# A change to a kernel

A Trainium2 kernel in Tile. Each change is traced through the code before it is run; then its result is given, and at the end why.

## The inputs

From the reference program:

~~~python
D_MODEL = 1024
BATCH = 1
SEQ = 512
DEPTH = 1
MIX_WIDTH = D_MODEL
ATTN_WIDTH = MIX_WIDTH // 2
LRU_WIDTH = MIX_WIDTH - ATTN_WIDTH
DIFF_HEAD_DIM = 64
DIFF_V_DIM = 2 * DIFF_HEAD_DIM
N_DIFF_HEADS = ATTN_WIDTH // DIFF_V_DIM
ROPE_DIM = DIFF_HEAD_DIM // 4
ROPE_THETA = 500000.0
Q_BLOCK = 128
LRU_BLOCKS = 8
LRU_BLOCK_WIDTH = LRU_WIDTH // LRU_BLOCKS
CONV_WIDTH = 4
CONV_PAD = (2, 1)
LRU_C = 8.0
N_DIRS = 2
N_KEYS = 128
N_EXPERTS = N_KEYS * N_KEYS
PEER_HEADS = 8
PEER_TOPK = 16
DIM_KEY = 128
HALF_KEY = DIM_KEY // 2
PEER_BLOCK = 128
PLE_DIM = 256
POS_OFFSET_MAX = 1024
EPS = 1e-6
Q_COLS = N_DIFF_HEADS * 2 * DIFF_HEAD_DIM
K_COLS = N_DIFF_HEADS * 2 * DIFF_HEAD_DIM
V_COLS = N_DIFF_HEADS * DIFF_V_DIM
IN_COLS = Q_COLS + K_COLS + V_COLS + 2 * LRU_WIDTH
kernel_name = "hybrid_diffattn_rglru_peer_encoder"
~~~

The reference program's inputs, by name, type and shape:

~~~text
x: float32 [1, 512, 1024]
p: float32 [1, 1, 512, 256]
positions: int32 [1, 512]
norm_mix_g: float32 [1, 1024]
w_in: float32 [1, 1024, 2560]
lambda_q1: float32 [1, 64]
lambda_k1: float32 [1, 64]
lambda_q2: float32 [1, 64]
lambda_k2: float32 [1, 64]
diff_norm_g: float32 [1, 128]
conv_w: float32 [1, 4, 512]
conv_b: float32 [1, 512]
lru_wa: float32 [1, 2, 8, 64, 64]
lru_ba: float32 [1, 2, 512]
lru_wx: float32 [1, 2, 8, 64, 64]
lru_bx: float32 [1, 2, 512]
lru_lambda: float32 [1, 2, 512]
lru_norm_g: float32 [1, 512]
w_out: float32 [1, 1024, 1024]
norm_ffn_g: float32 [1, 1024]
peer_wq: float32 [1, 1024, 1024]
peer_keys1: float32 [1, 128, 64]
peer_keys2: float32 [1, 128, 64]
peer_u: float32 [1, 16384, 1024]
peer_v: float32 [1, 16384, 1024]
norm_ple_g: float32 [1, 1024]
ple_w_gate: float32 [1, 1024, 1024]
ple_w_proj: float32 [1, 256, 1024]
final_norm_g: float32 [1024]
~~~

## The kernel

This version passes the check below. Parts that the changes do not touch are left out, as marked.

~~~python
import math
from contextlib import ExitStack
import numpy as np
import concourse.bass as bass
import concourse.tile as tile
from concourse import mybir
from concourse.masks import make_identity
from concourse._compat import with_exitstack
F32 = mybir.dt.float32
R = mybir.dt.float32r
BF = mybir.dt.bfloat16
I32 = mybir.dt.int32
U32 = mybir.dt.uint32
AF = mybir.ActivationFunctionType
ALU = mybir.AluOpType
AX = mybir.AxisListType
PSUM = bass.MemoryType.PSUM
P = 128
D = 1024
DK = D // P
T = 512
NT = T // P
EPS = 1e-6
HEADS = 8
K = 16
ROPE_THETA = 500000.0
LAMBDA_INIT = 0.8 - 0.6 * math.exp(-0.3 * 0)
NEG = -3.0e38
ND_U, ND_V = 3, 3
TB = 16
GBUFS = 4
BG_U, BG_V, SIDE = 4.0, 0.9, 0.9
C_MIX, C_FFN, C_PLE, C_CW, C_CB, C_BA, C_BX, C_LAM, C_LNG, C_DNG = 0, 8, 16, 24, 40, 44, 52, 60, 68, 72
N_VEC = 73
ROW_LEN = [K // (a + 1) for a in range(K)]
ROW_START = [sum(ROW_LEN[:a]) for a in range(K)]
NCAND = sum(ROW_LEN)
@with_exitstack
def trunk(ctx, tc, x, xT, pT, pos, w_lru, w_qkv, w_out, w_q, keys, wab, w_gate, w_proj,
          vec, row, ut, u, v, out, dbg=None):
    nc = tc.nc
    const = ctx.enter_context(tc.tile_pool(name="const", bufs=1))
    ident = const.tile([P, P], F32, name="ident")
    make_identity(nc, ident)
    ones = const.tile([P, P], F32, name="ones")
    nc.gpsimd.memset(ones, 1.0)
    vc = const.tile([P, N_VEC], F32, name="vc")
    nc.scalar.dma_start(vc, vec)
    warm = const.tile([P, 1], F32, name="warm")
    nc.scalar.activation(warm, ones[:, 0:1], AF.Sqrt)
    dng = const.tile([P, 1], F32, name="dng")
    nc.vector.tensor_scalar(dng, vc[:, C_DNG:C_DNG + 1], 1.0 - LAMBDA_INIT, None, op0=ALU.mult)
    h = const.tile([P, NT, D], F32, name="h")
    rstd = const.tile([P, 4, NT], F32, name="rstd")
    iota = const.tile([P, P], F32, name="iota")
    nc.gpsimd.iota(iota, pattern=[[1, P]], base=0, channel_multiplier=0, allow_small_or_imprecise_dtypes=True)
    iob = const.tile([P, K], BF, name="iob")
    nc.vector.tensor_copy(iob, iota[:, 0:K])
    starts = const.tile([P, K], BF, name="starts")
    dstart = const.tile([P, K], BF, name="dstart")
    for a in range(K):
        nc.gpsimd.memset(starts[:, a:a + 1], float(ROW_START[a]))
        nc.gpsimd.memset(dstart[:, a:a + 1], float(ROW_START[a] - (ROW_START[a - 1] if a else 0)))
    def col(c):
        return vc[:, c:c + 1]
    def split(src, hi, lo, scale=None):
        nc.scalar.activation(hi, src, AF.Copy, scale=1.0 if scale is None else scale)
        if scale is None:
            return nc.vector.tensor_sub(lo, src, hi.bitcast(F32))
        else:
            return nc.vector.scalar_tensor_tensor(lo, src, scale, hi.bitcast(F32), op0=ALU.mult, op1=ALU.subtract)
    def mm3(ps, lh, ll, rh, rl, first, last):
        nc.tensor.matmul(ps, lhsT=lh, rhs=rh, start=first, stop=False)
        nc.tensor.matmul(ps, lhsT=lh, rhs=rl, start=False, stop=False)
        nc.tensor.matmul(ps, lhsT=ll, rhs=rh, start=False, stop=last)
    def rsqrt_mean(dst, ss, n):
        nc.vector.tensor_scalar(dst, ss, 1.0 / n, EPS, op0=ALU.mult, op1=ALU.add)
        nc.scalar.activation(dst, dst, AF.Sqrt)
        nc.vector.reciprocal(dst, dst)
    def bcast_rows(pool, ps, cols):
        for i, c in enumerate(cols):
            dg = pool.tile([P, P], F32, tag="diag", name="dg", bufs=2)
            nc.vector.tensor_scalar(dg, ident, c, None, op0=ALU.mult)
            nc.tensor.matmul(ps[:, i * P:(i + 1) * P], lhsT=ones, rhs=dg, start=True, stop=True)
    with ExitStack() as st:
        res = st.enter_context(tc.tile_pool(name="res", bufs=1))
        wk = st.enter_context(tc.tile_pool(name="wk", bufs=2))
        tr = st.enter_context(tc.tile_pool(name="tr", bufs=2, space=PSUM))
        rc = st.enter_context(tc.tile_pool(name="rc", bufs=2, space=PSUM))
        sm_ = ExitStack()
        mm = sm_.enter_context(tc.tile_pool(name="mm", bufs=4, space=PSUM))
        qk = res.tile([P, NT, D], F32, name="qk")
        vh = res.tile([P, NT, T], R, name="vh")
        vl = res.tile([P, NT, T], R, name="vl")
        sq8 = res.tile([P, 64], F32, name="sq8")
        uc = res.tile([P, 4, T], F32, name="uc")
        gz = res.tile([P, 4, T], F32, name="gz")
        s1 = ExitStack()
        ga = s1.enter_context(tc.tile_pool(name="ga", bufs=1))
        gates = ga.tile([P, 16, T], F32, name="gates")
        av = ga.tile([P, 8, T], F32, name="av")
        sx = ExitStack()
        ra = sx.enter_context(tc.tile_pool(name="ra", bufs=1, side="right"))
        wr = sx.enter_context(tc.tile_pool(name="wr", bufs=2, side="right"))
        xgh = ra.tile([P, DK, T], R, name="xgh")
        xgl = ra.tile([P, DK, T], R, name="xgl")
        def lru_w(ct):
            w = wr.tile([P, DK, P], F32, tag="w", name="w", bufs=3)
            nc.sync.dma_start(w, w_lru[ct])
            wh = wr.tile([P, DK, P], R, tag="wh", name="wh")
            wl = wr.tile([P, DK, P], R, tag="wl", name="wl")
            split(w, wh, wl)
            return wh, wl
        def x_load(k2):
            xr = wr.tile([P, 2, T], F32, tag="w", name="xr", bufs=3)
            nc.sync.dma_start(xr, xT[2 * k2 * P:2 * (k2 + 1) * P, :].rearrange("(k p) t -> p k t", p=P))
            for kk in range(2):
                k = 2 * k2 + kk
                split(xr[:, kk, :], xgh[:, k, :], xgl[:, k, :], scale=col(C_MIX + k))
        x_load(0)
        wnext = lru_w(0)
        for k2 in range(1, 4):
            x_load(k2)
        def x_norm():
            for t in range(NT):
                nc.sync.dma_start(h[:, t, :], x[t * P:(t + 1) * P, :])
                nc.scalar.activation(gates[:, 12:14, :].rearrange("p a b -> p (a b)"), h[:, t, :], AF.Square,
                                     accum_out=rstd[:, 3, t:t + 1])
            rsqrt_mean(rstd[:, 0, :], rstd[:, 3, :], D)
        rb = ra.tile([P, T], F32, name="rb")
        sp = res.tile([P, 8], F32, name="sp")
        spz = res.tile([P, 8], F32, name="spz")
        spw = res.tile([P, 8], F32, name="spw")
        ncl = res.tile([P, 2, 8], F32, name="ncl")
        lam = res.tile([P, 4], F32, name="lam")
        sin = res.tile([P, NT, 8], F32, name="sin")
        cos = res.tile([P, NT, 8], F32, name="cos")
        def rates():
            lam8 = vc[:, C_LAM:C_LAM + 8]
            nc.vector.scalar_tensor_tensor(sp, lam8, -1.0, lam8, op0=ALU.mult, op1=ALU.min)
            nc.scalar.activation(spz, sp, AF.Exp)
            nc.vector.tensor_scalar(spw, spz, 2.0, None, op0=ALU.add)
            nc.vector.reciprocal(spw, spw)
            nc.vector.tensor_mul(spz, spz, spw)
            nc.vector.tensor_mul(spw, spz, spz)
            nc.vector.memset(sp, 1.0 / 21.0)
            for n in range(19, -1, -2):
                nc.vector.tensor_mul(sp, sp, spw)
                nc.vector.tensor_scalar(sp, sp, 1.0 / n, None, op0=ALU.add)
            nc.vector.tensor_mul(sp, sp, spz)
            nc.vector.tensor_scalar(spz, lam8, -1.0, 0.0, op0=ALU.mult, op1=ALU.max)
            nc.vector.scalar_tensor_tensor(sp, sp, 2.0, spz, op0=ALU.mult, op1=ALU.add)
            nc.vector.tensor_scalar(ncl[:, 0, :], sp, -8.0, None, op0=ALU.mult)
            nc.vector.tensor_scalar(ncl[:, 1, :], sp, 8.0, None, op0=ALU.mult)
            lamv = wk.tile([P, 4, 64], F32, name="lamv", bufs=1)
            nc.sync.dma_start(lamv, row[:, 0:256].to_broadcast([P, 256]).rearrange("p (a b) -> p a b", a=4))
# ... lines 157 to 162 left out
        def rotary():
            posi = wk.tile([P, NT], I32, name="posi", bufs=1)
            nc.sync.dma_start(posi, pos)
            posf = wk.tile([P, NT], F32, name="posf", bufs=1)
            nc.vector.tensor_copy(posf, posi)
            invf = wk.tile([P, 8], F32, name="invf", bufs=1)
            for i in range(8):
                nc.gpsimd.memset(invf[:, i:i + 1], float(np.float32(ROPE_THETA ** (-2.0 * i / 16.0))))
            ang = wk.tile([P, NT, 8], F32, name="ang", bufs=1)
            nc.vector.tensor_tensor(ang, posf[:, :, None].to_broadcast([P, NT, 8]),
                                    invf[:, None, :].to_broadcast([P, NT, 8]), op=ALU.mult)
            rnd = wk.tile([P, NT, 8], F32, name="rnd", bufs=1)
# ... lines 175 to 189 left out
        for ct in range(8):
# ... lines 191 to 195 left out
            ps = mm.tile([P, T], F32, tag="mm", name="ps")
            for k in range(DK):
                mm3(ps, wh[:, k, :], wl[:, k, :], xgh[:, k, :], xgl[:, k, :], k == 0, k == DK - 1)
            if ct == 0:
                psr = tr.tile([P, T], F32, tag="tr", name="psr")
                bcast_rows(wk, psr, [rstd[:, 0, t:t + 1] for t in range(NT)])
                nc.scalar.copy(rb, psr)
            if ct < 4:
                wa = wr.tile([P, 4, P], F32, tag="wa", name="wa")
                nc.sync.dma_start(wa, wab[ct])
                wah = wr.tile([P, 4, P], R, tag="wah", name="wah")
                wal = wr.tile([P, 4, P], R, tag="wal", name="wal")
                split(wa, wah, wal)
                up = wr.tile([P, T + 4], F32, tag="up", name="up", bufs=1)
# ... lines 210 to 216 left out
                uh = wr.tile([P, T], R, tag="uh", name="uh", bufs=1)
                ul = wr.tile([P, T], R, tag="ul", name="ul", bufs=1)
                split(uc[:, ct, :], uh, ul)
                for da in range(4):
                    i = da * 4 + ct
                    psg = rc.tile([P, T], F32, tag=("ro", "po")[da % 2], name="psg", bufs=1)
# ... lines 223 to 232 left out
        def recurrence():
# ... lines 234 to 236 left out
            for dc in range(8):
# ... lines 238 to 240 left out
                tmp = wk.tile([P, T], F32, tag="tmp", name="tmp")
# ... lines 242 to 260 left out
        for blk in range(3):
            accs = []
            for t in range(NT):
                pst = mm.tile([P, T], F32, tag="mm", name="pst")
                accs.append(pst)
            for k2 in range(4):
                w2 = wr.tile([P, 2, T], F32, tag="w", name="w2", bufs=3)
                nc.sync.dma_start(w2, w_qkv[blk, :, 2 * k2:2 * k2 + 2, :])
                wh2 = wr.tile([P, 2, T], R, tag="wh", name="wh2")
                wl2 = wr.tile([P, 2, T], R, tag="wl", name="wl2")
# ... lines 271 to 278 left out
            for t in range(NT):
# ... lines 280 to 284 left out
                if blk == 1:
# ... lines 286 to 289 left out
                    rt = wk.tile([P, 4, 16, 8], F32, tag="tmp", name="rt")
# ... lines 291 to 296 left out
        for _ in rg:
            pass
        sx.close()
        mx = st.enter_context(tc.tile_pool(name="mx", bufs=1, side="right", reuse_waits="tile"))
        rech = mx.tile([P, 4, T], R, name="rech")
        recl = mx.tile([P, 4, T], R, name="recl")
        wo = st.enter_context(tc.tile_pool(name="wo", bufs=1, side="right", reuse_waits="tile"))
        s1.close()
        sm_.close()
        mm = st.enter_context(tc.tile_pool(name="mm2", bufs=1, space=PSUM, reuse_waits="tile"))
        def wo_load(half):
            woh = wo.tile([P, 4, D], R, tag="woh", name="woh")
            wol = wo.tile([P, 4, D], R, tag="wol", name="wol")
            for k in range(4):
                w = wo.tile([P, D], F32, tag="w", name="w", bufs=2)
                nc.sync.dma_start(w, w_out[(half * 4 + k) * P:(half * 4 + k + 1) * P, :])
                split(w, woh[:, k, :], wol[:, k, :])
                yield None
            yield woh, wol
        def rec_out():
# ... lines 317 to 319 left out
            psq = rc.tile([P, T], F32, tag="ro", name="psq", bufs=1)
# ... lines 321 to 329 left out
            for t in range(NT):
                tt = slice(t * P, (t + 1) * P)
                for n in range(2):
                    ns = slice(n * T, (n + 1) * T)
                    psb = rc.tile([P, T], F32, tag="ro", name="psb", bufs=1)
# ... lines 335 to 341 left out
        at = st.enter_context(tc.tile_pool(name="at", bufs=1, reuse_waits="tile"))
        aw = st.enter_context(tc.tile_pool(name="aw", bufs=2, reuse_waits="tile"))
        ro = rec_out()
        oT = at.tile([P, 4, T], F32, name="oT")
        osq = at.tile([P, 4, T], F32, name="osq")
        rd = at.tile([P, 16], F32, name="rd")
        hq, wT = {}, {}
        def heads(hd):
            qkh = aw.tile([P, 2, T], R, tag="qkh", name="qkh")
            qkl = aw.tile([P, 2, T], R, tag="qkl", name="qkl")
            for s in range(2):
                pt = tr.tile([P, T], F32, tag="tr", name="pt")
                g = s * 4 + hd
                for t in range(NT):
                    nc.tensor.transpose(pt[:, t * P:(t + 1) * P], qk[:, t, g * P:(g + 1) * P], ident)
                split(pt, qkh[:, s, :], qkl[:, s, :])
            hq[hd] = qkh, qkl
        def scores(i):
            hd, qt = divmod(i, NT)
            qkh, qkl = hq[hd]
            sm = aw.tile([P, 8], F32, tag="sm", name="sm", bufs=4)
            pe = aw.tile([P, 2, T], F32, tag="pe", name="pe", bufs=3)
            pss = mm.tile([P, 2, T], F32, tag="ss", name="pss", bufs=2)
            qs = slice(qt * P, (qt + 1) * P)
            for m in range(2):
                r0, r1 = m * 64, m * 64 + 64
                mm3(pss[:, m, :], qkh[r0:r1, 0, qs], qkl[r0:r1, 0, qs], qkh[r0:r1, 1, :], qkl[r0:r1, 1, :],
                    True, True)
            nc.vector.reduce_max(sm[:, 0:2], pss, axis=AX.X)
            nc.vector.tensor_scalar(sm[:, 2:4], sm[:, 0:2], -0.125, None, op0=ALU.mult)
            for m in range(2):
                nc.scalar.activation(pe[:, m, :], pss[:, m, :], AF.Exp, scale=0.125, bias=sm[:, 2 + m:3 + m],
                                     accum_out=sm[:, 4 + m:5 + m])
            return sm, pe
        def combine(sm, pe):
            nc.vector.reciprocal(sm[:, 6:8], sm[:, 4:6])
            nc.vector.tensor_mul(sm[:, 7:8], sm[:, 7:8], lam[:, 2:3])
            nc.scalar.activation(pe[:, 1, :], pe[:, 1, :], AF.Copy, scale=sm[:, 7:8])
            nc.vector.scalar_tensor_tensor(pe[:, 0, :], pe[:, 0, :], sm[:, 6:7], pe[:, 1, :],
                                           op0=ALU.mult, op1=ALU.add)
        def turn(i, pe):
            hd, qt = divmod(i, NT)
            if qt == 0:
                wTh = aw.tile([P, NT, T], R, tag="wTh", name="wTh")
                wTl = aw.tile([P, NT, T], R, tag="wTl", name="wTl")
                wT[hd] = wTh, wTl
            wTh, wTl = wT[hd]
            pw = tr.tile([P, NT, P], F32, tag="tr", name="pw")
            for kt in range(NT):
                nc.tensor.transpose(pw[:, kt, :], pe[:, 0, kt * P:(kt + 1) * P], ident)
            split(pw, wTh[:, :, qt * P:(qt + 1) * P], wTl[:, :, qt * P:(qt + 1) * P])
        def values(hd):
            wTh, wTl = wT[hd]
            pso = rc.tile([P, T], F32, tag="po", name="pso", bufs=1)
            hs = slice(hd * P, (hd + 1) * P)
            for kt in range(NT):
                mm3(pso, vh[:, kt, hs], vl[:, kt, hs], wTh[:, kt, :], wTl[:, kt, :], kt == 0, kt == NT - 1)
            nc.scalar.activation(oT[:, hd, :], pso, AF.Copy, scale=1.0)
            nc.scalar.activation(osq[:, hd, :], pso, AF.Square)
        sp_ = {}
        for i in range(-2, 4 * NT + 2):
# ... lines 403 to 408 left out
            if i >= 0:
                next(ro, None)
            if 0 <= i - 1 < 16:
                turn(i - 1, sp_[i - 1][1])
            if i >= 5 and (i - 5) % 4 == 0:
                values((i - 5) // 4)
            if i >= 0:
                next(ro, None)
        for _ in ro:
            pass
        for x_ in wo_load(0):
            pass
        woh, wol = x_
        values(3)
        pq = tr.tile([P, T], F32, tag="tr", name="pq")
        for i in range(16):
            nc.tensor.matmul(pq[:, 2 * i:2 * i + 2], lhsT=osq[:, i // 4, (i % 4) * P:(i % 4 + 1) * P],
                             rhs=ones[:, 0:2], start=True, stop=True)
        nc.vector.tensor_copy(sq8[:, 0:32], pq[:, 0:32])
        rsqrt_mean(rd, sq8[:, 0:32].rearrange("p (t two) -> p t two", two=2)[:, :, 0], P)
        atth = aw.tile([P, NT, T], R, tag="wTh", name="atth")
        attl = aw.tile([P, NT, T], R, tag="wTl", name="attl")
        for hd in range(4):
            pb = tr.tile([P, T], F32, tag="tr", name="pb")
            bcast_rows(wk, pb, [rd[:, 4 * hd + t:4 * hd + t + 1] for t in range(NT)])
            nc.scalar.activation(oT[:, hd, :], oT[:, hd, :], AF.Copy, scale=dng)
            nc.vector.tensor_mul(oT[:, hd, :], oT[:, hd, :], pb)
            split(oT[:, hd, :], atth[:, hd, :], attl[:, hd, :])
        for t in range(NT):
            tt = slice(t * P, (t + 1) * P)
            for n in range(2):
                ns = slice(n * T, (n + 1) * T)
                psa = rc.tile([P, T], F32, tag=("ro", "po")[n], name="psa", bufs=1)
                for k in range(4):
                    mm3(psa, atth[:, k, tt], attl[:, k, tt], woh[:, k, ns], wol[:, k, ns], k == 0, k == 3)
                nc.vector.tensor_add(h[:, t, ns], h[:, t, ns], psa)
    if dbg is not None and "h1" in dbg:
        for t in range(NT):
            nc.sync.dma_start(dbg["h1"][t * P:(t + 1) * P, :], h[:, t, :])
        if "stop" in dbg:
            return
    peer = ctx.enter_context(tc.tile_pool(name="peer", bufs=1, reuse_waits="tile"))
    dram = ctx.enter_context(tc.tile_pool(name="dram", bufs=1, space=bass.MemoryType.DRAM))
    NU, NV = ND_U * P, ND_V * P
    NTB = NV // TB
    gd = dram.tile([NTB, P, P * TB], F32, name="gd")
    ld = dram.tile([P, P, NU], F32, name="ld")
    x2g = peer.tile([P, NT - ND_U, D], F32, name="x2g")
    qidx = peer.tile([P, NT - ND_U, P], I32, name="qidx")
    qidxv = peer.tile([P, NT - ND_V, P], I32, name="qidxv")
    qg = peer.tile([P, NT, P], F32, name="qg")
    gx = ctx.enter_context(ExitStack())
    gp = gx.enter_context(tc.tile_pool(name="gp", bufs=GBUFS, reuse_waits="tile"))
    pss = ctx.enter_context(ExitStack())
    psu = pss.enter_context(tc.tile_pool(name="psu", bufs=2, space=PSUM, reuse_waits="tile"))
    ux = ExitStack()
    xp = ux.enter_context(tc.tile_pool(name="xp", bufs=1, reuse_waits="tile"))
    x2h = xp.tile([P, DK, T], R, name="x2h")
    x2l = xp.tile([P, DK, T], R, name="x2l")
    up = ux.enter_context(tc.tile_pool(name="up", bufs=2, reuse_waits="tile"))
    def u_load(j):
        ur = up.tile([P, DK, P], F32, tag="ur", name="ur", bufs=3)
        nc.sync.dma_start(ur, ut[j])
        return ur
    def u_split(ur):
        uh = up.tile([P, DK, P], R, tag="uh", name="uh", bufs=3)
        ul = up.tile([P, DK, P], R, tag="ul", name="ul", bufs=3)
        pace.append(split(ur, uh, ul))
        return uh, ul
    def u_mm(uhl):
        uh, ul = uhl
        psl = psu.tile([P, NU], F32, tag="psl", name="psl")
        for k in range(DK):
            mm3(psl, uh[:, k, :], ul[:, k, :], x2h[:, k, 0:NU], x2l[:, k, 0:NU], k == 0, k == DK - 1)
        lg = up.tile([P, NU], F32, tag="lg", name="lg", bufs=3)
        nc.scalar.activation(lg, psl, AF.Gelu_apprx_tanh)
        return lg
    e0 = ExitStack()
    bp = e0.enter_context(tc.tile_pool(name="bp", bufs=1, side="right", reuse_waits="tile"))
    qh = bp.tile([P, HEADS, T], R, name="qh")
    ql = bp.tile([P, HEADS, T], R, name="ql")
    kh = bp.tile([P, 2 * P], R, name="kh")
    kl = bp.tile([P, 2 * P], R, name="kl")
    psb = e0.enter_context(tc.tile_pool(name="psb", bufs=2, space=PSUM, reuse_waits="tile"))
    with ExitStack() as st:
        nw = st.enter_context(tc.tile_pool(name="nw", bufs=2, side="right", reuse_waits="tile"))
        frow = nw.tile([P, D], F32, name="frow", bufs=1)
        nc.sync.dma_start(frow, row[:, 256:256 + D].to_broadcast([P, D]))
        x2 = nw.tile([P, NT, D], F32, name="x2", bufs=1)
        for t in range(NT):
            jk = nw.tile([P, D], F32, tag="junk", name="jk", bufs=1)
            nc.scalar.activation(jk, h[:, t, :], AF.Square, accum_out=rstd[:, 3, t:t + 1])
            rsqrt_mean(rstd[:, 2, t:t + 1], rstd[:, 3, t:t + 1], D)
            nc.scalar.activation(x2[:, t, :], h[:, t, :], AF.Copy, scale=rstd[:, 2, t:t + 1])
        for k in range(DK):
            pt = psb.tile([P, T], F32, tag="tr", name="pt")
            for t in range(NT):
                nc.tensor.transpose(pt[:, t * P:(t + 1) * P], x2[:, t, k * P:(k + 1) * P], ident)
            split(pt, x2h[:, k, :], x2l[:, k, :], scale=col(C_FFN + k))
        for hd in range(HEADS):
            w = nw.tile([P, DK, P], F32, tag="w", name="w", bufs=3)
            nc.sync.dma_start(w, w_q[hd])
            wh = nw.tile([P, DK, P], R, tag="wh", name="wh")
            wl = nw.tile([P, DK, P], R, tag="wl", name="wl")
            split(w, wh, wl)
            ps = psb.tile([P, T], F32, tag="mm", name="ps", bufs=2)
            for k in range(DK):
                mm3(ps, wh[:, k, :], wl[:, k, :], x2h[:, k, :], x2l[:, k, :], k == 0, k == DK - 1)
            split(ps, qh[:, hd, :], ql[:, hd, :])
        kr = nw.tile([P, 2 * P], F32, name="kr", bufs=1)
        nc.sync.dma_start(kr, keys)
        split(kr, kh, kl)
        for t in range(ND_U, NT):
            nc.vector.tensor_mul(x2g[:, t - ND_U, :], x2[:, t, :], frow)
    bw = e0.enter_context(tc.tile_pool(name="bw", bufs=2, side="right", reuse_waits="tile"))
    def topk(t, res):
        tt = slice(t * P, (t + 1) * P)
        v12 = bw.tile([P, 2, HEADS, K], F32, tag="v12", name="v12", bufs=1)
        i12 = bw.tile([P, 2, HEADS, K], U32, tag="i12", name="i12", bufs=1)
        for hd in range(HEADS):
            pk = psb.tile([P, 2, P], F32, tag="tr", name="pk")
            mm3(pk, qh[:, hd, tt], ql[:, hd, tt], kh, kl, True, True)
            sc = bw.tile([P, 2, P], F32, tag="sc", name="sc")
# ... lines 532 to 541 left out
        cand = bw.tile([P, HEADS, NCAND], F32, tag="cand", name="cand", bufs=1)
        a = 0
        while a < K:
# ... lines 545 to 549 left out
            if n > 1:
                dst = dst.rearrange("p h (n l) -> p h n l", l=ln)
                nc.vector.tensor_tensor(dst, v12[:, 0, :, a:b, None].to_broadcast([P, HEADS, n, ln]),
                                        v12[:, 1, :, None, 0:ln].to_broadcast([P, HEADS, n, ln]), op=ALU.add)
            else:
                nc.vector.tensor_tensor(dst, v12[:, 0, :, a:b].to_broadcast([P, HEADS, ln]),
                                        v12[:, 1, :, 0:ln], op=ALU.add)
            a = b
        yield 1.0
        tv = bw.tile([P, HEADS, K], F32, tag="tv", name="tv", bufs=1)
        tp_ = bw.tile([P, HEADS, K], U32, tag="tp", name="tp_", bufs=1)
        for hd in range(HEADS):
            c = cand[:, hd, :]
            va, vb = tv[:, hd, 0:8], tv[:, hd, 8:16]
# ... lines 564 to 568 left out
            if hd % 2:
                yield 1.2
        g = qg[:, t, :].rearrange("p (h k) -> p h k", h=HEADS)
        nc.vector.tensor_tensor(g, tv, tv[:, :, 0:1].to_broadcast([P, HEADS, K]), op=ALU.subtract)
        nc.scalar.activation(g, g, AF.Exp)
        gs = bw.tile([P, HEADS, 2], F32, tag="gs", name="gs")
        nc.vector.reduce_sum(gs[:, :, 0:1], g, axis=AX.X)
        nc.vector.reciprocal(gs[:, :, 1:2], gs[:, :, 0:1])
        nc.vector.tensor_tensor(g, g, gs[:, :, 1:2].to_broadcast([P, HEADS, K]), op=ALU.mult)
        yield 0.8
        S4 = [P, HEADS, K, K]
        H3 = [P, HEADS, K]
        tpb = bw.tile(H3, BF, tag="tpb", name="tpb", bufs=1)
        nc.vector.tensor_copy(tpb, tp_)
        i1f = bw.tile(H3, BF, tag="i1f", name="i1f", bufs=1)
        nc.vector.tensor_copy(i1f, i12[:, 0])
        i2b = bw.tile(H3, BF, tag="i2b", name="i2b", bufs=1)
        nc.vector.tensor_copy(i2b, i12[:, 1])
        d1 = bw.tile(H3, BF, tag="d1", name="d1", bufs=1)
        nc.vector.tensor_copy(d1[:, :, 0:1], i1f[:, :, 0:1])
        nc.vector.tensor_sub(d1[:, :, 1:K], i1f[:, :, 1:K], i1f[:, :, 0:K - 1])
        ge = bw.tile(S4, BF, tag="ge", name="ge", bufs=1)
        pr = bw.tile(S4, BF, tag="pr", name="pr", bufs=1)
        p8 = bw.tile([P, HEADS, K, 8], BF, tag="p8", name="p8", bufs=1)
        e1 = bw.tile(H3, F32, tag="e1", name="e1")
        e2 = bw.tile(H3, F32, tag="e2", name="e2")
        bq = bw.tile(H3, F32, tag="bq", name="bq", bufs=1)
        bqb = bw.tile(H3, BF, tag="bqb", name="bqb", bufs=1)
        def total(dst, src):
            nc.vector.tensor_add(p8, src[:, :, :, 0:8], src[:, :, :, 8:16])
            nc.vector.reduce_sum(dst, p8, axis=AX.X)
        nc.vector.tensor_tensor(ge, tpb[:, :, :, None].to_broadcast(S4),
                                starts[:, None, None, :].to_broadcast(S4), op=ALU.is_ge)
        yield 2.5
        nc.vector.tensor_tensor(pr, ge, d1[:, :, None, :].to_broadcast(S4), op=ALU.mult)
        total(e1, pr)
        yield 3
        nc.vector.tensor_tensor(pr, ge, dstart[:, None, None, :].to_broadcast(S4), op=ALU.mult)
        total(bq, pr)
        nc.vector.tensor_sub(bqb, tpb, bq)
        yield 3
        nc.vector.tensor_tensor(ge, bqb[:, :, :, None].to_broadcast(S4),
                                iob[:, None, None, :].to_broadcast(S4), op=ALU.is_equal)
        yield 2.2
        nc.vector.tensor_tensor(pr, ge, i2b[:, :, None, :].to_broadcast(S4), op=ALU.mult)
        total(e2, pr)
        yield 3
        f1, f2 = e1.rearrange("p h k -> p (h k)"), e2.rearrange("p h k -> p (h k)")
        if t >= ND_U:
            nc.vector.scalar_tensor_tensor(bq, e1, 128.0, e2, op0=ALU.mult, op1=ALU.add)
            nc.vector.tensor_copy(qidx[:, t - ND_U, :], bq.rearrange("p h k -> p (h k)"))
        if t >= ND_V:
            nc.vector.scalar_tensor_tensor(bq, e2, 128.0, e1, op0=ALU.mult, op1=ALU.add)
            nc.vector.tensor_copy(qidxv[:, t - ND_V, :], bq.rearrange("p h k -> p (h k)"))
        res.append((f1, f2))
        yield 0.8
    def build(t, f1, f2):
        trs = []
        for i, src in enumerate((f1, f2, qg[:, t, :])):
            pt = psb.tile([P, P], F32, tag="tr", name="ptt")
            nc.tensor.transpose(pt, src, ident)
            sT = bw.tile([P, P], F32, tag=f"sT{i}", name="sT", bufs=1)
            nc.scalar.copy(sT, pt)
            trs.append(sT)
        S3 = [P, 8, P]
        def hot(t0):
            o1 = bw.tile(S3, F32, tag="o1", name="o1")
            nc.vector.tensor_tensor(o1, iota[:, None, :].to_broadcast(S3),
                                    trs[0][:, t0:t0 + 8, None].to_broadcast(S3), op=ALU.is_equal)
            o2 = bw.tile(S3, F32, tag="o2", name="o2")
            nc.vector.tensor_tensor(o2, iota[:, None, :].to_broadcast(S3),
                                    trs[1][:, t0:t0 + 8, None].to_broadcast(S3), op=ALU.is_equal)
            for i in range(8):
                nc.scalar.activation(o2[:, i, :], o2[:, i, :], AF.Copy, scale=trs[2][:, t0 + i:t0 + i + 1])
            return o1, o2
        o12 = hot(0)
        yield 2.3
        for t0 in range(0, P, 8):
            if t0 % TB == 0:
                sg = bw.tile([P, P, TB], F32, tag="sg", name="sg")
# ... lines 649 to 651 left out
            for q in range(0, 8, 4):
                pg = psb.tile([P, 4, P], F32, tag="pg", name="pg", bufs=2)
                for i in range(q, q + 4):
                    nc.tensor.matmul(pg[:, i - q, :], lhsT=o1[:, i, :], rhs=o2[:, i, :], start=True, stop=True)
                s0 = t0 % TB + q
                nc.scalar.copy(sg[:, :, s0:s0 + 4].rearrange("p j t -> p t j"), pg)
# ... lines 658 to 661 left out
    def behind(ins):
        tc.add_manual_dep(ins.ins, pace[-1].ins.name,
                          mybir.DependencyInfo(mybir.DependencyClass.NoSync, mybir.DependencyReason.DATA),
                          reason="pace")
    def gather(dst, table, idx):
        g = nc.gpsimd.indirect_dma_start(out=dst, out_offset=None, in_=table,
                                         in_offset=bass.IndirectOffsetOnAxis(ap=idx, axis=0))
        tc.add_manual_dep(g.ins, pace[-1].ins.name,
                          mybir.DependencyInfo(mybir.DependencyClass.Sync, mybir.DependencyReason.DATA), reason="pace")
    def rows(items):
        got = []
        n = 0
        for i, (kind, t, k) in enumerate(items):
            while n < len(items) and n < i + GBUFS - 1:
                kd, tn, kn = items[n]
                if kd != "g":
                    rr = gp.tile([P, D], F32, tag="rr", name="rr")
                    if kd == "u":
                        gather(rr, u, qidx[:, tn - ND_U, kn:kn + 1])
                    else:
                        gather(rr, v, qidxv[:, tn - ND_V, kn:kn + 1])
                    got.append(rr)
                else:
                    got.append(None)
                n += 1
            rr = got[i]
            if kind == "u":
                if k % 16 == 0:
                    act = gp.tile([P, 16], F32, tag="act", name="act", bufs=2)
                jk = gp.tile([P, D], F32, tag="jk", name="jk", bufs=1)
                behind(nc.vector.tensor_tensor_reduce(jk, rr, x2g[:, t - ND_U, :], 1.0, 0.0, ALU.mult, ALU.add,
                                                      act[:, k % 16:k % 16 + 1]))
                yield 1.15
            elif kind == "g":
                nc.scalar.activation(act, act, AF.Gelu_apprx_tanh)
                nc.vector.tensor_mul(qg[:, t, k:k + 16], qg[:, t, k:k + 16], act)
            else:
                behind(nc.vector.scalar_tensor_tensor(h[:, t, :], rr, qg[:, t, k:k + 1], h[:, t, :],
                                                      op0=ALU.mult, op1=ALU.add))
                yield 1.15
    def u_items(t):
        return [x_ for c in range(0, P, 16) for x_ in [("u", t, k) for k in range(c, c + 16)] + [("g", t, c)]]
    def uv_items(t):
        r_ = []
        for c in range(0, P + 16, 16):
            if c < P:
                r_ += [("u", t, k) for k in range(c, c + 16)]
            if c:
                r_ += [("v", t, k) for k in range(c - 16, c)]
            if c < P:
                r_ += [("g", t, c)]
        return r_
    def weave(*gens):
        spent = [[0.0, i, g] for i, g in enumerate(gens)]
        while spent:
            m = min(spent)
            c = next(m[2], None)
            if c is None:
                spent.remove(m)
            else:
                m[0] += c
                yield c
    def early():
        res = {t: [] for t in range(NT)}
        for t in range(NT - 1, ND_V - 1, -1):
            yield from topk(t, res[t])
        yield from beside(making(res), side, SIDE)
    def making(res):
        yield from topk(0, res[0])
        for t in range(ND_U):
            if t + 1 < ND_V:
                yield from weave(build(t, *res[t][0]), topk(t + 1, res[t + 1]))
            else:
                yield from build(t, *res[t][0])
        for t in range(ND_U, ND_V):
            yield from rows(u_items(t))
            yield from build(t, *res[t][0])
    def beside(main, side, ratio):
        debt = 0.0
        for c in main:
            yield c
            debt += c * ratio
            while debt > 0:
                d = next(side, None)
                if d is None:
                    break
                debt -= d
                yield d
    class Background:
        def __init__(self, gen):
            self.gen, self.debt, self.done = gen, 0.0, False
        def run(self, us):
            self.debt += us
            while self.debt > 0 and not self.done:
                c = next(self.gen, None)
                if c is None:
                    self.done = True
                else:
                    self.debt -= c
    side = rows([x_ for t in range(ND_V, NT) for x_ in uv_items(t)])
    bg = Background(early())
    ahead = [u_split(u_load(j)) for j in range(2)]
# ... lines 764 to 773 left out
    vp = vx.enter_context(tc.tile_pool(name="vp", bufs=2, side="right", reuse_waits="tile"))
    psv = pss.enter_context(tc.tile_pool(name="psv", bufs=1, space=PSUM, reuse_waits="tile"))
    acc = [[psv.tile([P, T], F32, name=f"acc{t}{n}") for n in range(2)] for t in range(ND_V)]
    JC, LC = 8, 4
    chunk = {}
    def v_load(j):
        vr = vp.tile([P, D], F32, tag="vr", name="vr", bufs=3)
        nc.sync.dma_start(vr, v[j * P:(j + 1) * P, :])
        if j % JC == 0:
            gc = vp.tile([P, NTB, JC, TB], F32, tag="gc", name="gc")
            nc.sync.dma_start(gc, gd[:, :, j * TB:(j + JC) * TB].rearrange("b p (j t) -> p b j t", t=TB))
            chunk["g"] = gc
        if j % LC == 0:
            lc = vp.tile([P, LC, NU], F32, tag="lc", name="lc")
            nc.sync.dma_start(lc, ld[j:j + LC].rearrange("j p t -> p j t"))
            chunk["l"] = lc
        return vr, chunk["g"][:, :, j % JC, :], chunk["l"][:, j % LC, :]
    def v_prep(vr, gj, lg):
        vh = vp.tile([P, D], R, tag="vh", name="vh")
        vl = vp.tile([P, D], R, tag="vl", name="vl")
        pace.append(split(vr, vh, vl))
        am = vp.tile([P, NTB, TB], F32, tag="am", name="am")
        nbu = NU // TB
# ... lines 797 to 800 left out
        ah = vp.tile([P, NV], R, tag="ah", name="ah")
        al = vp.tile([P, NV], R, tag="al", name="al")
        split(am, ah, al)
        return vh, vl, ah, al
    def v_mm(j, vh, vl, ah, al):
        for t in range(ND_V):
            tt = slice(t * P, (t + 1) * P)
            for n in range(2):
                ns = slice(n * T, (n + 1) * T)
                mm3(acc[t][n], ah[:, tt], al[:, tt], vh[:, ns], vl[:, ns], j == 0, j == P - 1)
    wt = ctx.enter_context(tc.tile_pool(name="wt", bufs=1, reuse_waits="tile"))
    wgh = wt.tile([P, DK, D], R, name="wgh")
    wgl = wt.tile([P, DK, D], R, name="wgl")
    pp = wt.tile([P, NT, D], F32, name="pp")
    gple = wt.tile([P, D], F32, name="gple")
    gfin = wt.tile([P, D], F32, name="gfin")
    def prepare():
        nc.sync.dma_start(gple, row[:, 256 + D:256 + 2 * D].to_broadcast([P, D]))
        nc.sync.dma_start(gfin, row[:, 256 + 2 * D:256 + 3 * D].to_broadcast([P, D]))
        for t in range(NT):
            for n in range(2):
                ns = slice(n * T, (n + 1) * T)
                psp = psu.tile([P, T], F32, tag="psl", name="psp")
                ph, pl = wgh[:, 0:2, 0:T], wgl[:, 0:2, 0:T]
                wph, wpl = wgh[:, 2:4, :], wgl[:, 2:4, :]
                if t == 0 and n == 0:
                    for k in range(2):
                        w = gp.tile([P, D], F32, tag="rr", name="w")
                        nc.sync.dma_start(w[:, 0:T], pT[k * P:(k + 1) * P, :])
                        split(w[:, 0:T], ph[:, k, :], pl[:, k, :])
                        w = gp.tile([P, D], F32, tag="rr", name="w")
                        nc.sync.dma_start(w, w_proj[k * P:(k + 1) * P, :])
                        split(w, wph[:, k, :], wpl[:, k, :])
                        yield 1.8
                tt = slice(t * P, (t + 1) * P)
                for k in range(2):
                    mm3(psp, ph[:, k, tt], pl[:, k, tt], wph[:, k, ns], wpl[:, k, ns], k == 0, k == 1)
                nc.scalar.copy(pp[:, t, ns], psp)
                yield 0.5
        for k in range(DK):
            w = gp.tile([P, D], F32, tag="rr", name="w")
            nc.sync.dma_start(w, w_gate[k * P:(k + 1) * P, :])
            split(w, wgh[:, k, :], wgl[:, k, :])
            yield 1.2
    def finish(t, pool, tag, psp, ptag):
        sm = wt.tile([P, 4], F32, tag="sm", name="sm", bufs=4)
        x3 = pool.tile([P, D], F32, tag=tag, name="x3")
        nc.scalar.activation(x3, h[:, t, :], AF.Square, accum_out=sm[:, 0:1])
        rsqrt_mean(sm[:, 1:2], sm[:, 0:1], D)
        nc.vector.scalar_tensor_tensor(x3, h[:, t, :], sm[:, 1:2], gple, op0=ALU.mult, op1=ALU.mult)
        yield 1.5
        x3h = pool.tile([P, DK, P], R, tag=tag, name="x3h")
        x3l = pool.tile([P, DK, P], R, tag=tag, name="x3l")
        for k2 in range(2):
            pt = psp.tile([P, 4, P], F32, tag=ptag, name="pt")
            for k in range(4):
                nc.tensor.transpose(pt[:, k, :], x3[:, (4 * k2 + k) * P:(4 * k2 + k + 1) * P], ident)
            split(pt, x3h[:, 4 * k2:4 * k2 + 4, :], x3l[:, 4 * k2:4 * k2 + 4, :])
            yield 0.7
        sg = pool.tile([P, D], F32, tag=tag, name="sg")
        for n in range(2):
            ns = slice(n * T, (n + 1) * T)
            psg = psp.tile([P, T], F32, tag=ptag, name="psg")
# ... lines 864 to 868 left out
            yield 1.2
        nc.scalar.activation(sg, h[:, t, :], AF.Square, accum_out=sm[:, 2:3])
        rsqrt_mean(sm[:, 3:4], sm[:, 2:3], D)
        nc.vector.scalar_tensor_tensor(sg, h[:, t, :], sm[:, 3:4], gfin, op0=ALU.mult, op1=ALU.mult)
        nc.sync.dma_start(out[t * P:(t + 1) * P, :], sg)
        yield 1.5
    def late():
        yield from side
        yield from prepare()
        for t in range(ND_V, NT):
            yield from finish(t, gp, "rr", psu, "psl")
    bg = Background(late())
    vld = v_load(0)
# ... lines 882 to 890 left out
    tl = ctx.enter_context(tc.tile_pool(name="tl", bufs=12, side="right", reuse_waits="tile"))
# ... lines 892 to 896 left out
    pst = ctx.enter_context(tc.tile_pool(name="pst", bufs=6, space=PSUM, reuse_waits="tile"))
# ... lines 898 to 902 left out
    def f(name):
        return np.asarray(i[name])
    x = f("x")[0]
    w_in = f("w_in")[0]
    k1, k2 = f("peer_keys1")[0], f("peer_keys2")[0]
# ... lines 908 to 917 left out
    def pc(a):
        return a.reshape(-1, P).T
# ... lines 920 to 923 left out
    row = np.concatenate([f("lambda_q1")[0], f("lambda_k1")[0], f("lambda_q2")[0], f("lambda_k2")[0],
                          f("norm_ffn_g")[0], f("norm_ple_g")[0], f("final_norm_g")])[None]
# ... lines 926 to 944 left out
def kernel(**inputs):
# ... lines 946 to 949 left out
    for name, a in layout(inputs).items():
        arrays[f"in_{name}_dram"] = a
        args.append(nc.dram_tensor(f"in_{name}_dram", a.shape, mybir.dt.from_np(a.dtype), kind="ExternalInput").ap())
    args.append(nc.dram_tensor("out_0_dram", (T, D), F32, kind="ExternalOutput").ap())
# ... lines 954 to 958 left out
~~~

## The check

Each version is built for the chip and then run in the instruction-level simulator with its race detector on. The run must end, and the outputs must be finite and agree with the reference within bounds. A version can fail by a data race, a semaphore race, a deadlock, NaN or inf, wrong values, a read of memory that it has not written, or a refusal by the build. The simulator fills memory that was never written with NaN and refuses most reads of bytes that still belong to an earlier tile. Tile gives a tile its slot at its first write; tiles of one tag take their slots in the order in which the code first writes them, while other ready work may be reordered; a deadlock over slots is found when the kernel is built.

## Change 1, to the kernel above

~~~diff
--- before.py
+++ after.py
@@ -52,6 +52,7 @@
     nc.vector.tensor_scalar(dng, vc[:, C_DNG:C_DNG + 1], 1.0 - LAMBDA_INIT, None, op0=ALU.mult)
     h = const.tile([P, NT, D], F32, name="h")
     rstd = const.tile([P, 4, NT], F32, name="rstd")
+    xn = const.tile([P, NT, D], F32, name="xn")
     iota = const.tile([P, P], F32, name="iota")
     nc.gpsimd.iota(iota, pattern=[[1, P]], base=0, channel_multiplier=0, allow_small_or_imprecise_dtypes=True)
     iob = const.tile([P, K], BF, name="iob")
@@ -89,7 +90,7 @@
         rc = st.enter_context(tc.tile_pool(name="rc", bufs=2, space=PSUM))
         sm_ = ExitStack()
         mm = sm_.enter_context(tc.tile_pool(name="mm", bufs=4, space=PSUM))
-        qk = res.tile([P, NT, D], F32, name="qk")
+        qk = xn
         vh = res.tile([P, NT, T], R, name="vh")
         vl = res.tile([P, NT, T], R, name="vl")
         sq8 = res.tile([P, 64], F32, name="sq8")
@@ -414,18 +415,19 @@
                 values((i - 5) // 4)
             if i >= 0:
                 next(ro, None)
-        for _ in ro:
-            pass
-        for x_ in wo_load(0):
-            pass
-        woh, wol = x_
-        values(3)
+        gffn = uc[:, 2:4, :].rearrange("p a b -> p (a b)")
+        nc.sync.dma_start(gffn, row[:, 256:256 + D].to_broadcast([P, D]))
         pq = tr.tile([P, T], F32, tag="tr", name="pq")
         for i in range(16):
             nc.tensor.matmul(pq[:, 2 * i:2 * i + 2], lhsT=osq[:, i // 4, (i % 4) * P:(i % 4 + 1) * P],
                              rhs=ones[:, 0:2], start=True, stop=True)
         nc.vector.tensor_copy(sq8[:, 0:32], pq[:, 0:32])
         rsqrt_mean(rd, sq8[:, 0:32].rearrange("p (t two) -> p t two", two=2)[:, :, 0], P)
+        for _ in ro:
+            pass
+        for x_ in wo_load(0):
+            pass
+        woh, wol = x_
         atth = aw.tile([P, NT, T], R, tag="wTh", name="atth")
         attl = aw.tile([P, NT, T], R, tag="wTl", name="attl")
         for hd in range(4):
@@ -442,6 +444,11 @@
                 for k in range(4):
                     mm3(psa, atth[:, k, tt], attl[:, k, tt], woh[:, k, ns], wol[:, k, ns], k == 0, k == 3)
                 nc.vector.tensor_add(h[:, t, ns], h[:, t, ns], psa)
+            nc.scalar.activation(uc[:, 0:2, :].rearrange("p a b -> p (a b)"), h[:, t, :], AF.Square,
+                                 accum_out=rstd[:, 3, t:t + 1])
+            rsqrt_mean(rstd[:, 2, t:t + 1], rstd[:, 3, t:t + 1], D)
+            nc.vector.scalar_tensor_tensor(xn[:, t, :], h[:, t, :], rstd[:, 2, t:t + 1], gffn,
+                                           op0=ALU.mult, op1=ALU.mult)
     if dbg is not None and "h1" in dbg:
         for t in range(NT):
             nc.sync.dma_start(dbg["h1"][t * P:(t + 1) * P, :], h[:, t, :])
@@ -453,14 +460,13 @@
     NTB = NV // TB
     gd = dram.tile([NTB, P, P * TB], F32, name="gd")
     ld = dram.tile([P, P, NU], F32, name="ld")
-    x2g = peer.tile([P, NT - ND_U, D], F32, name="x2g")
     qidx = peer.tile([P, NT - ND_U, P], I32, name="qidx")
     qidxv = peer.tile([P, NT - ND_V, P], I32, name="qidxv")
     qg = peer.tile([P, NT, P], F32, name="qg")
     gx = ctx.enter_context(ExitStack())
     gp = gx.enter_context(tc.tile_pool(name="gp", bufs=GBUFS, reuse_waits="tile"))
     pss = ctx.enter_context(ExitStack())
-    psu = pss.enter_context(tc.tile_pool(name="psu", bufs=2, space=PSUM, reuse_waits="tile"))
+    psu = pss.enter_context(tc.tile_pool(name="psu", bufs=2, space=PSUM, side="right", reuse_waits="tile"))
     ux = ExitStack()
     xp = ux.enter_context(tc.tile_pool(name="xp", bufs=1, reuse_waits="tile"))
     x2h = xp.tile([P, DK, T], R, name="x2h")
@@ -492,19 +498,12 @@
     psb = e0.enter_context(tc.tile_pool(name="psb", bufs=2, space=PSUM, reuse_waits="tile"))
     with ExitStack() as st:
         nw = st.enter_context(tc.tile_pool(name="nw", bufs=2, side="right", reuse_waits="tile"))
-        frow = nw.tile([P, D], F32, name="frow", bufs=1)
-        nc.sync.dma_start(frow, row[:, 256:256 + D].to_broadcast([P, D]))
-        x2 = nw.tile([P, NT, D], F32, name="x2", bufs=1)
         for t in range(NT):
-            jk = nw.tile([P, D], F32, tag="junk", name="jk", bufs=1)
-            nc.scalar.activation(jk, h[:, t, :], AF.Square, accum_out=rstd[:, 3, t:t + 1])
-            rsqrt_mean(rstd[:, 2, t:t + 1], rstd[:, 3, t:t + 1], D)
-            nc.scalar.activation(x2[:, t, :], h[:, t, :], AF.Copy, scale=rstd[:, 2, t:t + 1])
-        for k in range(DK):
-            pt = psb.tile([P, T], F32, tag="tr", name="pt")
-            for t in range(NT):
-                nc.tensor.transpose(pt[:, t * P:(t + 1) * P], x2[:, t, k * P:(k + 1) * P], ident)
-            split(pt, x2h[:, k, :], x2l[:, k, :], scale=col(C_FFN + k))
+            for k2 in range(2):
+                pt = psb.tile([P, 4, P], F32, tag="tr", name="pt")
+                for k in range(4):
+                    nc.tensor.transpose(pt[:, k, :], xn[:, t, (4 * k2 + k) * P:(4 * k2 + k + 1) * P], ident)
+                split(pt, x2h[:, 4 * k2:4 * k2 + 4, t * P:(t + 1) * P], x2l[:, 4 * k2:4 * k2 + 4, t * P:(t + 1) * P])
         for hd in range(HEADS):
             w = nw.tile([P, DK, P], F32, tag="w", name="w", bufs=3)
             nc.sync.dma_start(w, w_q[hd])
@@ -518,8 +517,6 @@
         kr = nw.tile([P, 2 * P], F32, name="kr", bufs=1)
         nc.sync.dma_start(kr, keys)
         split(kr, kh, kl)
-        for t in range(ND_U, NT):
-            nc.vector.tensor_mul(x2g[:, t - ND_U, :], x2[:, t, :], frow)
     bw = e0.enter_context(tc.tile_pool(name="bw", bufs=2, side="right", reuse_waits="tile"))
     def topk(t, res):
         tt = slice(t * P, (t + 1) * P)
@@ -689,7 +686,7 @@
                 if k % 16 == 0:
                     act = gp.tile([P, 16], F32, tag="act", name="act", bufs=2)
                 jk = gp.tile([P, D], F32, tag="jk", name="jk", bufs=1)
-                behind(nc.vector.tensor_tensor_reduce(jk, rr, x2g[:, t - ND_U, :], 1.0, 0.0, ALU.mult, ALU.add,
+                behind(nc.vector.tensor_tensor_reduce(jk, rr, xn[:, t, :], 1.0, 0.0, ALU.mult, ALU.add,
                                                       act[:, k % 16:k % 16 + 1]))
                 yield 1.15
             elif kind == "g":
~~~

### Trace

1. Hunks, in order.
 - `xn = const.tile([P, NT, D], F32)`: new tile, 4·1024·4 = 16384 bytes per partition, kernel lifetime.
 - `qk = xn`: 16384 bytes leave pool `res`; the name `qk` now means `xn`.
 - Attention tail: the call `values(3)` is removed; `gffn` (view of `uc[:, 2:4, :]`) is filled by DMA; the `pq` sums move ahead of the draining of `ro` and of `wo_load(0)`.
 - Output loop: squares go into `uc[:, 0:2, :]`, sums into `rstd[:, 3, t]`, the reciprocal root into `rstd[:, 2, t]`, and `xn[:, t, :]` is written.
 - `x2g` (4096 bytes) leaves `peer`; `psu` gets `side="right"`.
 - `frow`, `x2`, `jk` leave `nw`; transposes read `xn`, four to a bank, and split into `x2h`/`x2l` by token slice.
 - The `x2g` products go; `rows` reads `xn[:, t, :]`.

2. Who writes `oT[:, 3]` and `osq[:, 3]` without the removed call? The loop is `range(-2, 4 * NT + 2)`, so i runs from -2 to 17. `if i >= 5 and (i - 5) % 4 == 0` fires at 5, 9, 13 and 17, which gives `values(0)` to `values(3)`. The last quarter of `wT[3]` comes from `turn(15)` at i = 16, ahead of i = 17. The removed call was a second computation of the same data. `pq` at i//4 = 3 reads written bytes.

3. Does the early `pq` block touch what `ro` still uses? `pq` takes a `tr` slot; the printed part of `rec_out` uses tag `ro`. `rd` is read only in the later head loop. `atth` and `attl` still follow all of `values`, so slots of `wTh`/`wTl` come free through earlier matmuls. `wo_load(0)` still follows the drained `ro`. No new cycle appears.

4. Is `uc` dead when `gffn` lands? `uc` is written in the first loop by lines partly left out; its readers include `split(uc[:, ct, :], uh, ul)`, and others may lie in `recurrence` and `rec_out`, which are partly left out. `rg` is exhausted well before. `ro` has had up to 36 `next` calls, and its printed tail fills `psb` and works per token; whether an unseen later line reads `uc` cannot be told. Reads already traced order the DMA through Tile's tracking. No fault follows from printed lines.

5. Shapes and offsets of the new norm. `uc[:, 0:2, :]` and `uc[:, 2:4, :]` are 2·512 = 1024 contiguous floats each and disjoint. `row` starts with four 64-long vectors, so 256 is where `norm_ffn_g` begins. For t = 0 the Square reads `h[:, 0, :]` after both halves n = 0, 1 are added; the same holds at t = 1 and t = 3. All operands of the ScalarE and VectorE instructions are in SBUF except `psa` as before.

6. Can the `xn` writes hit live `qk` data? The last readers of `qk` are transposes in `heads`, traced before the output loop. They concern the same tile object, so the write waits for them. Aliasing by name only makes that dependency visible.

7. New transposes. `pt` is [128, 4, 128] fp32 = 2048 bytes, one bank. At t = 0, k2 = 0 the columns are 0 to 511; at t = 3, k2 = 1 they are 512 to 1023. The split writes `x2h[:, 4*k2:4*k2+4, t*P:(t+1)*P]`, so 4 tokens × 2 halves cover all 8×512. The gain formerly applied as `col(C_FFN + k)` is already in `xn` through `gffn`; it is applied once. For gathered tokens (t = 3) `xn[:, 3, :]` equals the old `x2 * frow`. Values agree.

8. PSUM. `psu` holds 2 banks; `psb` has tags `tr`, `mm`, `pg` with 2 each, 6 banks; the sum is 8. Later `psv` has 3·2 = 6 accumulators plus 2, again 8. Putting `psu` at the other end leaves six contiguous banks; this closes.

9. Space: does SBUF still hold everything once `xn` never goes away? In phase one the move from `res` to `const` is neutral. Afterwards `res` is closed, while `xn` stays: +16384, −4096 for `x2g`, net +12288 in every later phase. The largest later sets have to be added.
 `const` in bytes, rounded to 32: ident 512, ones 512, vc 320, warm 32, dng 32, h 16384, rstd 64, iota 512, iob, starts, dstart 96, xn 16384; total 34848.
 `peer`: qidx 512, qidxv 512, qg 2048; total 3072.
 `gp`: rr 4·4096, act 2·64, jk 4096; total 20608.
 Common part: 58528.

10. Value phase, with `vp` and `wt` both open (`wt` is opened after `vp`, before the matmul loop that uses `v_prep`). NTB = 384/16 = 24.
 `vp`: vr 3·4096 = 12288; gc 2·24·8·16·4 = 24576; lc 2·4·384·4 = 12288; vh and vl 16384; am 3072; ah and al 6144; total 74752.
 `wt`: wgh and wgl 65536; pp 16384; gple and gfin 8192; sm 4·32 = 128; total 90240.
 Sum: 58528 + 74752 + 90240 = 223520 bytes. The Trainium skill's SBUF page gives 224 KiB active and about 208 KiB usable after the descriptor scratch, i.e. 212992. The excess is 10528 bytes. Without the change the same sum is 211232, which fits with 1760 to spare.

11. Cross-check in the key phase, after `nw` closes and `bw` opens. `xp` 32768; `up` 3·(4096·3) + 3·1536 = 41472; `bp` 16384·2 + 2048 = 34816. Printed `bw` tiles: v12 and i12 2048, sc 2048, cand 8·50·4 = 1600, tv and tp 1024, gs 128, four bf16 tiles 1024, ge and pr 8192, p8 2048, e1 and e2 2048, bq and bqb 768, sT 1536, o1 and o2 16384, sg 16384; total 55232.
 Sum: 58528 + 32768 + 41472 + 34816 + 55232 = 222816, above 212992 by 9824; before the change 210528, inside it. Two separate phases sat within 2.5 KiB of that limit, and the 12288 added bytes push both over. Removing 24576 bytes from `nw` helps neither, since `nw` is closed by then. Unseen tiles can only add. The one loose end is how much scratch is reserved: `kernel` is partly left out, and a smaller reservation would raise the limit toward 229376.

12. Weighing. Values, ordering, PSUM and the dropped `values(3)` hold on the printed lines; reuse of `uc` is an unseen dependency. The space excess is independent of schedule and is met when pools are placed, before any run. The forecast is a refusal by the build for lack of SBUF, with the size of the scratch reservation as the remaining doubt.

Verdict before the run: the build refuses it (chance of passing: 27 in 100).

### Result

The version was refused by the build.

~~~text
ValueError: Not enough space for pool "bw" with 53.9375 kb per partition, max_allocated=0 in MemoryType.SB. There was 44.1875 kb per partition left
  Pool allocated at kernel.py:520
  line 952, in kernel: trunk(tc, *args)
~~~

## Trying a fix

Step 11 found this: "bw" wants 53.9375 kb, exactly its 55232 bytes, and 44.1875 kb remain, 9984 short because `xn` stays in `const`. Step 10's value phase needs the same cure. Rows 0 to 2 of `xn` die after the transposes, so later tiles can live there.

~~~diff
--- before.py
+++ after.py
@@ -630,5 +630,5 @@
         S3 = [P, 8, P]
         def hot(t0):
-            o1 = bw.tile(S3, F32, tag="o1", name="o1")
+            o1 = xn[:, 1 + (t0 // 8) % 2, :].rearrange("p (i j) -> p i j", j=P)
             nc.vector.tensor_tensor(o1, iota[:, None, :].to_broadcast(S3),
                                     trs[0][:, t0:t0 + 8, None].to_broadcast(S3), op=ALU.is_equal)
@@ -686,5 +686,5 @@
                 if k % 16 == 0:
                     act = gp.tile([P, 16], F32, tag="act", name="act", bufs=2)
-                jk = gp.tile([P, D], F32, tag="jk", name="jk", bufs=1)
+                jk = xn[:, 0, :]
                 behind(nc.vector.tensor_tensor_reduce(jk, rr, xn[:, t, :], 1.0, 0.0, ALU.mult, ALU.add,
                                                       act[:, k % 16:k % 16 + 1]))
@@ -810,6 +810,6 @@
     wgl = wt.tile([P, DK, D], R, name="wgl")
     pp = wt.tile([P, NT, D], F32, name="pp")
-    gple = wt.tile([P, D], F32, name="gple")
-    gfin = wt.tile([P, D], F32, name="gfin")
+    gple = xn[:, 1, :]
+    gfin = xn[:, 2, :]
     def prepare():
         nc.sync.dma_start(gple, row[:, 256 + D:256 + 2 * D].to_broadcast([P, D]))
~~~

The view for `jk` frees 4096 bytes and the two `o1` views free 8192: 49344 bytes remain for a 47040-byte "bw". In the value phase `jk`, `gple` and `gfin` free the full 12288. Row 3 stays intact for `rows`, and Tile orders each reuse after earlier readers. The risks are a left-out `hot` call that breaks the alternation, which costs overlap but no correctness if its tile is consumed first, and the unseen readers of `uc`. Chance of passing: 81 in 100.

The patched version passed the check.

The run confirms that the freed bytes let every pool fit and that the values agree; it was not made on a chip. The patch cures the fault. Its alternation of the two `o1` rows rests on left-out `hot` calls. It gives up rows 0 to 2 of `xn` after the transposes, and the fills of `gple` and `gfin` now wait for the last `o1` readers. In the key phase a single-buffered `sg` would free the same 8192 bytes as the `o1` hunk; that was not run. No hunk was tested alone.

## Why change 1 failed

Pools that are open together must fit in one partition's SBUF, whatever the schedule, so a tile's lifetime counts as much as its size. Before the change `qk` ended with `res` and `x2` with `nw`; only the small `x2g` lived on beside `bw`, `vp` and `wt`. The bytes taken from `nw` cannot help, because `nw` is closed before `bw` opens. Reusing dead rows is sound because with ND_U = ND_V = 3 `rows` reads only `xn[:, 3, :]`.

On a chip. The build refuses this version, so no program exists and nothing reaches a chip.

The trace in hindsight. The forecast was right, and step 11 decided it.

Step 11's sums are right, but the limit that they are held against is slightly high, so the real shortage is 9984 bytes and not 9824. With its other pools at 167584, the room is 212832, 160 bytes below the limit used; no printed line explains the 160.

The result settles the scratch doubt: no smaller reservation raised the limit.

Step 10's second overflow was not run, since the build stopped at `bw`. Its tile sums recount correctly, and the patched version, which passes, returns that phase to 211232 bytes.

Step 9 is too wide in "net +12288 in every later phase": while `nw` is open, the 24576 bytes it loses make that phase 12288 smaller. From `bw` through the value phase the figure holds.

Step 4 left `uc` open on left-out lines; the patched version keeps `gffn` there and passes.

To carry over. When a tile moves from a pool that closes to one that lives for the whole kernel, add its bytes to every later phase and recount each set of pools open together; bytes freed in a pool already closed by then do not count.
